# A change to a kernel

A Trainium2 kernel in raw Bass. Each change is traced through the code before it is run; then its result is given, and at the end why.

## The inputs

From the reference program:

~~~python
D_MODEL = 2048
BATCH = 1
SEQ = 256
DEPTH = 1
DEC_BATCH = 8
DEC_SEQ = 8
PAST_LEN = 2048
PAGE_SIZE = 128
SSM_EXPAND = 2
D_INNER = SSM_EXPAND * D_MODEL
SSM_HEAD_DIM = 64
SSM_HEADS = D_INNER // SSM_HEAD_DIM
SSM_GROUPS = 8
SSM_STATE = 128
SSM_CONV = 4
SSM_CHUNK = 128
XBC_DIM = D_INNER + 2 * SSM_GROUPS * SSM_STATE
SC_DIM = D_MODEL
SC_CONV = 3
D_FF = 5632
FFN_CONV = 3
PLE_DIM = 256
EPS = 1e-6
IN_SPLITS = (D_INNER, XBC_DIM, SSM_HEADS, SC_DIM, SC_DIM, SC_DIM, D_MODEL, D_MODEL)
IN_DIM = sum(IN_SPLITS)
kernel_name = "hybrid_ssd_shortconv_convffn_step"
_drawn_inputs = setup_inputs
def setup_inputs(seed: int = 0) -> dict:
    key = jax.random.key(seed)
    ks = iter(jax.random.split(key, 48))
    f32 = jnp.float32
    def nrm(shape, scale=1.0):
        return jax.random.normal(next(ks), shape, f32) * scale
    def gain(shape):
        return 1.0 + nrm(shape, 0.05)
    log_dt = jax.random.uniform(next(ks), (DEPTH, SSM_HEADS), f32,
                                minval=math.log(1e-3), maxval=math.log(1e-1))
    dt0 = jnp.exp(log_dt)
    dt_bias = dt0 + jnp.log(-jnp.expm1(-dt0))
    a_log = jnp.log(jax.random.uniform(next(ks), (DEPTH, SSM_HEADS), f32, minval=1.0, maxval=16.0))
    return {
        'x_prompt': nrm((BATCH, SEQ, D_MODEL)),
        'x_sample': nrm((DEC_BATCH, DEC_SEQ, D_MODEL)),
        'state_ssm': nrm((DEPTH, DEC_BATCH, SSM_HEADS, SSM_HEAD_DIM, SSM_STATE), 0.1),
        'state_ssm_conv': nrm((DEPTH, DEC_BATCH, SSM_CONV - 1, XBC_DIM)),
        'state_short_conv': nrm((DEPTH, DEC_BATCH, SC_CONV - 1, SC_DIM)),
        'state_ffn_conv': nrm((DEPTH, DEC_BATCH, FFN_CONV - 1, D_FF)),
        'p_prompt': nrm((DEPTH, BATCH, SEQ, PLE_DIM)),
        'p_sample': nrm((DEPTH, DEC_BATCH, DEC_SEQ, PLE_DIM)),
        'norm_mix': gain((DEPTH, D_MODEL)),
        'w_in': nrm((DEPTH, D_MODEL, IN_DIM), D_MODEL ** -0.5),
        'ssm_conv_w': nrm((DEPTH, SSM_CONV, XBC_DIM), 0.5),
        'ssm_conv_b': nrm((DEPTH, XBC_DIM), 0.02),
        'ssm_dt_bias': dt_bias,
        'ssm_a_log': a_log,
        'ssm_d': gain((DEPTH, SSM_HEADS)),
        'ssm_norm': gain((DEPTH, D_INNER)),
        'w_ssm_out': nrm((DEPTH, D_INNER, D_MODEL), D_INNER ** -0.5),
        'sc_conv_w': nrm((DEPTH, SC_CONV, SC_DIM), SC_CONV ** -0.5),
        'w_sc_out': nrm((DEPTH, SC_DIM, D_MODEL), SC_DIM ** -0.5),
        'w_o': nrm((DEPTH, D_MODEL, D_MODEL), D_MODEL ** -0.5),
        'norm_ffn': gain((DEPTH, D_MODEL)),
        'w_ffn_gate': nrm((DEPTH, D_MODEL, D_FF), D_MODEL ** -0.5),
        'w_ffn_up': nrm((DEPTH, D_MODEL, D_FF), D_MODEL ** -0.5),
        'ffn_conv_w': nrm((DEPTH, FFN_CONV, D_FF), FFN_CONV ** -0.5),
        'ffn_conv_b': nrm((DEPTH, D_FF), 0.02),
        'w_ffn_down': nrm((DEPTH, D_FF, D_MODEL), D_FF ** -0.5),
        'norm_ple': gain((DEPTH, D_MODEL)),
        'w_ple': nrm((DEPTH, PLE_DIM, D_MODEL), PLE_DIM ** -0.5),
        'w_ple_gate': nrm((DEPTH, D_MODEL, D_MODEL), D_MODEL ** -0.5),
        'norm_final': gain((D_MODEL,)),
    }
def setup_inputs(seed=0):
    import zlib
    import numpy as np
    out = dict(_drawn_inputs(seed))
    spreads = {}
    factors = {'ssm_d': 4.308, 'ffn_conv_b': 6.966, 'norm_ple': 8.0}
    for name, (base, spread) in spreads.items():
        noise = np.random.default_rng([zlib.crc32(name.encode()), seed]).standard_normal(out[name].shape)
        drawn = base * np.exp(spread * noise) if base else spread * noise
        out[name] = __import__('jax').numpy.asarray(drawn.astype(out[name].dtype))
    for name, factor in factors.items():
        out[name] = (out[name] * factor).astype(out[name].dtype)
    return out
~~~

## The kernel

This version passes the check below. Parts that the changes do not touch are left out, as marked.

~~~python
import concourse.bass as bass
from concourse import mybir
from contextlib import ExitStack
F32 = mybir.dt.float32
F32R = mybir.dt.float32r
ALU = mybir.AluOpType
ACT = mybir.ActivationFunctionType
P = 128
DM = 2048
SEQ = 256
NB, LB = 8, 8
NS = NB * LB
NT = SEQ + NS
DI = 4096
HEADS, HD, GROUPS, NST = 64, 64, 8, 128
HPG = HEADS // GROUPS
XBC = DI + 2 * GROUPS * NST
DFF = 5632
PLE = 256
EPS = 1e-6
KM = DM // P
K_X, K_SC, K_F = 4, 3, 3
# ... lines 23 to 30 left out
PW = 1024
RING = 4
AHEAD = 3
def padded(taps):
    first = SEQ + taps - 1
    step = LB + taps - 1
    return first, step, first + NB * step
PARAMS = {}
# ... lines 39 to 42 left out
    PARAMS[_name] = (_n, _rows)
    _n += _rows
N_PARAMS = _n
PARAM_BLOCKS = -(-N_PARAMS // P)
PARAM_SOURCE = {"cx": "ssm_conv_w", "cxb": "ssm_conv_b", "gy": "ssm_norm", "g1": "norm_mix",
                "cs": "sc_conv_w", "g2": "norm_ffn", "cf": "ffn_conv_w", "cfb": "ffn_conv_b",
                "g3": "norm_ple"}
# ... lines 50 to 55 left out
        self.per = sum(pieces_of(s) for s in steps)
# ... lines 57 to 63 left out
        head = x(0, 1, 2) + [("dtab", 0)] + x(3, 4, 5)
    else:
        head = x(0, 1) + [("norm", 0)] + x(2, 3, 4) + OUT8 + x(5)
# ... lines 67 to 90 left out
    Seg("ssm", 0, 0, 1, ssm_steps(True)),
    Seg("ssm", 0, 1, GROUPS, ssm_steps(False), "ssm"),
# ... lines 93 to 110 left out
def hybrid_decoder(nc, ins, outs, scratch):
    ctx = ExitStack()
    with ctx:
        def sem(name):
            return ctx.enter_context(nc.semaphore(name))
        def fixed(name, shape, dt=F32):
            return ctx.enter_context(nc.sbuf_tensor(name, shape, dt))
        def region():
            return ExitStack()
        raw = [fixed(f"raw{s}", [P, PW]) for s in range(RING)]
        whi = [fixed(f"whi{s}", [P, PW], F32R) for s in range(RING)]
        wlo = [fixed(f"wlo{s}", [P, PW], F32R) for s in range(RING)]
        n_hi = fixed("n_hi", [P, KM, NT], F32R)
        n_lo = fixed("n_lo", [P, KM, NT], F32R)
# ... lines 125 to 128 left out
        ident = fixed("ident", [P, P])
        ones = fixed("ones", [P, P])
        tri = fixed("tri", [P, P])
        after = fixed("after", [P, P])
        tri_s = fixed("tri_s", [NS, NS + NB])
        after_s = fixed("after_s", [NS, NS])
        ptab = fixed("ptab", [P, N_PARAMS])
# ... lines 136 to 139 left out
        rstd = fixed("rstd", [P, NT])
# ... lines 141 to 144 left out
        ssm = region()
        def s1(name, shape, dt=F32):
            return ssm.enter_context(nc.sbuf_tensor(name, shape, dt))
# ... lines 148 to 154 stand in the diff
            return pro.enter_context(nc.sbuf_tensor(name, shape, dt))
        xrow = s0("xrow", [P, 3, DM])
        xt0 = s0("xt0", [P, KM, NT])
# ... lines 158 to 165 stand in the diff
        zs = s1("zs", [P, 4, NT])
        xpad_mem = s1("xpad", [P, 2 * WX + 10])
        xpad = [xpad_mem[:, i * WX:i * WX + WX + 9] for i in range(2)]
        cv = s1("cv", [P, 2, WX])
# ... lines 170 to 186 left out
        gd = s1("gd", [P, 4])
        ssm.close()
        post = region()
        def s2(name, shape, dt=F32):
            return post.enter_context(nc.sbuf_tensor(name, shape, dt))
        acc_b = s2("acc_b", [P, KM, NT])
        xt = s2("xt", [P, KM, NT])
# ... lines 194 to 203 left out
        nt = s2("nt", [P, 2, 4, NT])
# ... lines 205 to 211 left out
        yrow = [free_b[:, 0:DM], free_b[:, DM:2 * DM], nt[:].rearrange("p a b c -> p (a b c)")[:, 0:DM]]
        gain_rows = s2("gain_rows", [P, DM])
# ... lines 214 to 226 stand in the diff
        WINDOW = NS - SHIFT * (NB - 1)
        N_CONSTS, DVE_LINKS = 8, {"ssm": 34, "sc": 8, "mix": 4, "ffn": 8, "ple": 4}
        flat3 = "p a b -> p (a b)"
        xst, sst = xstate[:].rearrange(flat3), sstate[:].rearrange(flat3)
# ... lines 231 to 237 stand in the diff
        N_PARAM_LOADS = 2 + sum(1 for row, rows in PARAMS.values() for b in range(PARAM_BLOCKS)
                                if max(row, b * P) < min(row + rows, b * P + P))
# ... lines 240 to 242 left out
        raw_loaded = [sem(f"raw_loaded{s}") for s in range(RING)]
        hi_split = sem("hi_split")
        lo_split = sem("lo_split")
# ... lines 246 to 251 left out
        x_loaded = [sem(f"x_loaded{i}") for i in range(4)]
        params_loaded, cols_loaded = sem("params_loaded"), sem("cols_loaded")
        ident_ready, consts_ready, zeroed = sem("ident_ready"), sem("consts_ready"), sem("zeroed")
        x_turned, x_kept_a, x_kept_v = sem("x_turned"), sem("x_kept_a"), sem("x_kept_v")
# ... lines 256 to 261 stand in the diff
        dt_turned, a_kept, dt_sums, dt_decay, heads_ready = (
            sem("dt_turned"), sem("a_kept"), sem("dt_sums"), sem("dt_decay"), sem("heads_ready"))
# ... lines 264 to 292 left out
        def wait(eng, s, value):
            if not isinstance(value, int) or value > 0:
                eng.wait_ge(s, value)
        def first_piece(seg, it):
            return seg.piece0 + (it - seg.start) * seg.per
        def at(i, n=1, size=1):
            return slice(i * size, (i + n) * size) if isinstance(i, int) else bass.ds(i * size, n * size)
# ... lines 300 to 312 left out
        def walk(eng, visit, own=None, links=None):
# ... lines 314 to 373 left out
        def tail_blocks():
            for table, first, rows, _ in TAILS:
                flat = table[:].rearrange("p i k t -> p (i k t)")
# ... lines 377 to 383 left out
        def tail_stores():
            for _, first, rows, name in TAILS:
                n_prompt = rows // (NB + 1)
                for out_name, lo, hi in ((name + "_prompt", 0, n_prompt), (name + "_sample", n_prompt, rows)):
                    dst = outs[out_name][0].rearrange("b k (t f) -> (b k t) f", f=P)
# ... lines 389 to 409 left out
        def _(sp):
            x_rows = ins["x_prompt"][0].rearrange("(c p) d -> p c d", p=P)
            for i in range(4):
                cols = slice(i * DM // 4, (i + 1) * DM // 4)
# ... lines 414 to 429 stand in the diff
                    slot = (seg.piece0 + pos) % RING
                    if pos % 2 == 0:
                        wait(sp, lo_split, base + pos + 1 - RING + 1)
# ... lines 433 to 440 stand in the diff
            sp.wait_ge(tails_stored, 16 * len(list(tail_stores())))
            sp.wait_ge(y_stored, 16 * 3)
        def raw_count(seg, it, pos):
            return 16 * ((seg.piece0 + pos) // RING + 1) + 16 * (seg.per // RING) * (it - seg.start)
# ... lines 445 to 456 left out
                pos += pieces_of(step)
        @block.scalar
# ... lines 459 to 475 stand in the diff
                    wait(act, multiplied, n - RING + 1)
                    activate(whi[slot][:], raw[slot][:], copy).then_inc(hi_split, 1)
            def load_pair(g, q):
                row = (HPG * g + 2 * q) * HD
# ... lines 480 to 506 stand in the diff
                activate(dst, xt[:, 2 * i:2 * i + 2, :], ACT.Square).then_inc(sq_ready, 1)
            def last_squares(it, half):
                i = 2 * it + half
                act.wait_ge(ple_added, 2 * i + 2)
                act.wait_ge(sq_added, ADDED[4] + i)
                activate(sq_pair[half], final[:, 2 * half:2 * half + 2, :], ACT.Square).then_inc(sq_ready, 1)
# ... lines 513 to 516 left out
            def fin(seg, it, j, outs_end):
# ... lines 518 to 521 left out
                activate(c_hi[:, j, :], chunk[:, j, :], copy).then_inc(c_hi_ready, 1)
            def silu_x(g, i):
                act.wait_ge(conv_done, 6 * g + i + 1)
                wait(act, yg_ready, 4 * (g - 1) + (i + 1 if i < 4 else 4))
                dst = xs[:, i, :] if i < 4 else bc[:, i - 4, :]
                activate(dst[:, 0:SEQ], prompt_of(cv[:, i % 2], K_X), ACT.Silu)
                activate(dst[:, SEQ:NT].rearrange("p (b l) -> p b l", l=LB), samples_of(cv[:, i % 2], K_X),
                         ACT.Silu).then_inc(xs_ready, 1)
            def tasks(seg, it, step, pos, outs_end):
# ... lines 531 to 543 stand in the diff
                        act.dma_start(fsrow[:, 0:5, :], ffn_past[0:5 * P].rearrange("(r p) f -> p r f", p=P)
                                      ).then_inc(ftab_loaded, 16)
# ... lines 546 to 550 left out
                    if j == 5:
                        act.wait_ge(pe_kept, 1)
                        activate(peT_hi[:], pef, copy).then_inc(pe_hi, 1)
                    squares(2, j)
                elif kind == "out" and seg.name == "ffnend":
# ... lines 556 to 561 left out
                    if j == 6:
                        act.wait_ge(tail_kept, N_TAIL_BLOCKS)
                        for dst, src in tail_stores():
                            act.dma_start(dst, src).then_inc(tails_stored, 16)
                    if j == 7:
                        with nc.allow_non_contiguous_dma(reason="one row to all partitions"):
                            act.dma_start(gain_rows[:], ins["norm_final"].rearrange("(a n) -> a n", a=1)
                                          .broadcast_to([P, DM])).then_inc(gains_loaded, 16)
                    squares(3, j)
                elif kind == "rms":
                    rms(j)
# ... lines 573 to 579 stand in the diff
                    activate(heads_tab[:, :, 3:5, :].rearrange("p g c h -> p c g h"),
                             ps[:, 5, 0:2 * HEADS].rearrange("p (c g h) -> p c g h", c=2, g=GROUPS), ACT.Exp)
                    activate(heads_tab[0:NS, :, 5, :],
                             ps[0:NS, 5, 2 * HEADS:3 * HEADS].rearrange("p (g h) -> p g h", g=GROUPS), ACT.Exp)
                    activate(heads_tab[:, :, 12, :],
                             ps[:, 6, 0:HEADS].rearrange("p (g h) -> p g h", g=GROUPS), ACT.Exp).then_inc(dt_decay, 1)
                elif kind == "unit" and step[1] == "x":
                    act.wait_ge(multiplied, pw(seg, it, pos + 1))
# ... lines 588 to 594 stand in the diff
                    unit_ps = ps[:, j % 2, :]
                    activate(prompt_of(xpad[j % 2], K_X, K_X - 1), unit_ps[:, 0:SEQ], copy)
                    activate(samples_of(xpad[j % 2], K_X, K_X - 1),
                             unit_ps[:, SEQ:NT].rearrange("p (b l) -> p b l", l=LB), copy).then_inc(xpad_filled, 1)
                    if j:
                        silu_x(g, j - 1)
                elif kind == "unit" and step[1] == "z":
                    if j == 0:
                        silu_x(g, 5)
                        wait(act, vs_done, g)
# ... lines 605 to 610 left out
                elif kind == "ssd2":
                    for quad in range(5):
                        act.wait_ge(q_min, 5 * g + quad + 1)
                        part = wm[:, quad, :] if quad < 4 else wm[0:NS, quad, :]
# ... lines 615 to 692 left out
                elif kind == "end":
# ... lines 694 to 697 left out
                    for c in range(2):
                        act.wait_ge(y_gained, 3 * (KM // 4 - 1))
                        part = yrow[c][:, 0:DM - 512]
                        activate(part, part, copy, scale=rms_t[:, c:c + 1]).then_inc(y_scaled_a, 1)
                    for c in range(3):
# ... lines 703 to 706 left out
                        dst = (outs["y_prompt"][0, c * P:(c + 1) * P, :] if c < 2
# ... lines 708 to 713 left out
        def _(dve):
            own = Own(dve, dve_own)
            v = nc.vector
            tt, ts, stt = v.tensor_tensor, v.tensor_scalar, v.scalar_tensor_tensor
            MUL, ADD, SUB = ALU.mult, ALU.add, ALU.subtract
            def split_lo(seg, it, step, pos):
                for slot, n, p_ in split_steps(seg, it, step, pos):
                    dve.wait_ge(hi_split, n + 1)
                    tt(wlo[slot][:], raw[slot][:], whi[slot][:].bitcast(F32), SUB).then_inc(lo_split, 1)
            def mean_square(n):
                dve.wait_ge(sq_summed, SUMS[n])
# ... lines 725 to 747 stand in the diff
                tt(c_lo[:, j, :], chunk[:, j, :], c_hi[:, j, :].bitcast(F32), SUB).then_inc(c_ready, 1)
            def taps(dst, pad, weights, bias, n):
                own(ts(dst, pad[:, 0:n], weights[0], bias, MUL, ADD) if bias is not None
# ... lines 751 to 768 left out
            def quad_min(g, quad):
# ... lines 770 to 772 left out
                for i in range(n):
                    h = (4 * (quad % 2) if quad < 4 else 0) + i
                    last = ts(wm[0:rows, quad, i * width:(i + 1) * width],
                              ps[0:rows, bank, i * width:(i + 1) * width],
                              hcol[0:rows, 6 + c, h:h + 1], 0.0, SUB, ALU.min)
                last.then_inc(q_min, 1)
            def tasks(seg, it, step, pos, outs_end):
# ... lines 780 to 808 stand in the diff
                    own(ts(w[3], w[2], 2.0, None, ADD))
                    own(v.reciprocal(w[3], w[3]))
                    own(tt(w[3], w[2], w[3], MUL))
# ... lines 812 to 819 left out
                    ts(w[1], w[0], hvec[:, 2:3], -1.0, MUL, MUL).then_inc(dt_done, 1)
# ... lines 821 to 989 left out
                elif kind == "end":
                    dve.wait_ge(sq_summed, SUMS[4])
                    for rows, cols in ((P, slice(0, 2)), (NS, slice(2, 3))):
                        mean = rms_t[0:rows, cols]
# ... lines 994 to 997 left out
                    for c in range(3):
                        rows = P if c < 2 else NS
                        scale = rms_t[0:rows, c:c + 1]
                        if c == 2:
                            dve.wait_ge(y_gained, 3 * (KM // 4 - 1))
                            part = yrow[c][0:rows, 0:DM - 512]
# ... lines 1004 to 1011 left out
        def _(pool):
            g_ = nc.gpsimd
# ... lines 1014 to 1022 left out
            g_.affine_select(out=after[:], in_=after[:], compare_op=ALU.is_gt, fill=0.0, base=0,
                             pattern=[[-1, P]], channel_multiplier=1).then_inc(consts_ready, 1)
            own = Own(pool, pool_own)
# ... lines 1026 to 1033 left out
            own(g_.affine_select(out=last8, in_=last8, compare_op=ALU.is_ge, fill=0.0, base=LB - 1,
                                 pattern=[[LB, NB]], channel_multiplier=-1))
            own(g_.affine_select(out=tri_s[:, 0:NS], in_=tri_s[:, 0:NS], compare_op=ALU.is_ge, fill=0.0, base=0,
# ... lines 1037 to 1042 stand in the diff
                wait(pool, before, tile_n - 1)
                g_.tensor_copy(samples_of(pad, taps, 0, taps - 1),
                               state[:, :, at(t)].rearrange("p (b k) a -> p b (k a)", b=NB)).then_inc(past, 1)
# ... lines 1046 to 1049 left out
            def tasks(seg, it, step):
                kind, j = step[0], step[-1]
                g = it if seg.name == "ssm" else GROUPS
# ... lines 1053 to 1059 stand in the diff
                                g_.memset(xpad[i][:, 0:K_X - 1], 0.0)
                        wait(pool, conv_done, 6 * g)
                        conv_tab = ptab[:, PARAMS["cx"][0]:PARAMS["cx"][0] + (K_X + 1) * (XBC // P)].rearrange(
# ... lines 1063 to 1069 left out
                                  xpast, xtail_kept, j, 6 * g + j, conv_done)
                    if j == 2:
# ... lines 1072 to 1079 stand in the diff
                    wait(pool, f_ready, 4 * g)
                    gy = PARAMS["gy"][0]
                    g_.tensor_copy(gnrm[:], ptab[:, at(gy + 4 * g, 4)]).then_inc(gnrm_ready, 1)
                elif kind == "pair":
                    pool.wait_ge(ea_exp, 2 * g + j // 2 + 1)
                    pool.wait_ge(h0_loaded[j % 2], 16 * (2 * g + j // 2 + 1))
                    wait(pool, hn_stored[j % 2], 16 * (2 * g + j // 2))
                    for half in range(2):
                        b = slice(4 * half, 4 * half + 4)
                        g_.tensor_tensor(hn[j % 2][:, b, :], h0[j % 2][:, b, :],
                                         ea[:, j, P + NS + 4 * half:P + NS + 4 * half + 4].unsqueeze(2)
                                         .broadcast_to([P, 4, P]), ALU.mult).then_inc(hd_done, 1)
# ... lines 1092 to 1145 left out
        def _(pe):
            mm, turn = nc.tensor.matmul, nc.tensor.transpose
# ... lines 1148 to 1151 left out
            def piece_ready(seg, it, pos):
                wait(pe, lo_split, first_piece(seg, it) + pos + 1)
                return (seg.piece0 + pos) % RING
            def token_rows(c):
                return slice(c * P, c * P + (P if c < 2 else NS))
            def bank_free(seg, it, step):
                kind, j = step[1], step[-1]
                g = it
                early = seg.start == 0 and j < 2
# ... lines 1161 to 1166 stand in the diff
                        wait(pe, z_ready, 4 * g)
                    else:
                        wait(pe, xpad_filled, 6 * g + j - 1)
# ... lines 1170 to 1231 left out
            def rms_sum(n):
# ... lines 1233 to 1235 left out
                last.then_inc(sq_summed, 1)
            def turn_rows(it):
                pe.wait_ge(ple_added, 4 * it)
                for c in range(3):
                    rows = P if c < 2 else NS
# ... lines 1241 to 1253 stand in the diff
                    for n in range(6):
                        rows = P if n < 5 else 64
                        last = turn(ps[:, 2 + n // 4, (n % 4) * P:(n % 4) * P + rows], fsrow[0:rows, n, :],
# ... lines 1257 to 1287 left out
            def tasks(seg, it, step, pos):
                kind, j = step[0], step[-1]
# ... lines 1290 to 1316 stand in the diff
                        pe.wait_ge(out_added, 8 * (seg.chunk0 + it - 1) + j - 1)
                    slot = piece_ready(seg, it, pos)
# ... lines 1319 to 1323 left out
                    for t in range(2):
                        for kk in range(4):
                            cols = slice(kk * 256 + t * P, kk * 256 + t * P + P)
# ... lines 1327 to 1329 left out
                elif kind == "ple":
# ... lines 1331 to 1339 left out
                    for t in range(4):
                        if j % 2 and t == 3:
                            pe.wait_ge(var_ready, 2 + j // 2)
                        for kk in range(2):
                            cols = slice(kk * 512 + t * P, kk * 512 + t * P + P)
                            last = three(ps[:, 4 * (j % 2) + t, 0:NT], whi[slot][:, cols], wlo[slot][:, cols],
                                         peT_hi[:, kk, :], peT_lo[:, kk, :], kk == 0, kk == 1)
                    last.then_inc(multiplied, 1)
# ... lines 1348 to 1353 stand in the diff
                            rows = P if c < 2 else NS
                            last = turn(ps[0:rows, bank, c * HEADS:(c + 1) * HEADS], wm[0:HEADS, i, token_rows(c)],
                                        ident[0:HEADS, 0:HEADS])
# ... lines 1357 to 1365 left out
                    mm(ps[:, 6, 0:HEADS], ones[:], dta(1, P), start=False, stop=True).then_inc(dt_sums, 1)
# ... lines 1367 to 1389 left out
                elif kind == "ssd2":
# ... lines 1391 to 1399 left out
                    for half in range(2):
                        for i in range(2):
                            q = 2 * half + i
                            c0 = i * (P + NS + NB)
                            for h in range(2):
                                dst = ps[h * HD:(h + 1) * HD, 6 + half, :]
# ... lines 1406 to 1491 left out
def kernel(**inputs):
# ... lines 1493 to 1497 left out
    arrays, ins, outs = {}, {}, {}
# ... lines 1499 to 1501 left out
        ins[name] = nc.dram_tensor(f"in_{name}", a.shape, _mybir.dt.from_np(a.dtype), kind="ExternalInput").ap()
    for name, shape in _OUTS:
        outs[name] = nc.dram_tensor(f"out_{name}", shape, F32, kind="ExternalOutput").ap()
    scratch = nc.dram_tensor("residual", (P, KM, NT), F32, kind="Internal").ap()
# ... lines 1506 to 1508 left out
~~~

## The check

Each version is built for the chip and then run in the instruction-level simulator with its race detector on. The run must end, and the outputs must be finite and agree with the reference within bounds. A version can fail by a data race, a semaphore race, a deadlock, NaN or inf, wrong values, a read of memory that it has not written, or a refusal by the build. The simulator fills memory that was never written with NaN and refuses most reads of bytes that still belong to an earlier tile.

## Change 1, to the kernel above

~~~diff
--- before.py
+++ after.py
@@ -148,7 +148,7 @@
         N_KC = 13
         heads_tab = s1("heads_tab", [P, GROUPS, N_KC, HPG])
         hvec = s1("hvec", [HEADS, 3])
-        dcol = s1("dcol", [P, HEADS // 2])
+        drow = s1("drow", [P, HEADS])
         xstate = s1("xstate", [P, NB * (K_X - 1), XBC // P])
         pro = region()
         def s0(name, shape, dt=F32):
@@ -158,8 +158,14 @@
         prow = s0("prow", [P, PARAM_BLOCKS, P])
         xsrow = s0("xsrow", [P, 9, P])
         ssrow = s0("ssrow", [P, 2, P])
-        sq0 = s0("sq0", [P, 2, 4, NT])
-        nt0 = s0("nt0", [P, 2, 4, NT])
+        xg = s0("xg", [P, KM, NT])
+        sq_a = s0("sq_a", [P, 512])
+        sq_v = s0("sq_v", [P, 512])
+        ssq = s0("ssq", [P, 3, 4])
+        ms = s0("ms", [P, 3])
+        rcol = s0("rcol", [P, 3])
+        grow = s0("grow", [KM, P])
+        g1col = s0("g1col", [P, KM])
         pro.close()
         xs = s1("xs", [P, 4, NT])
         bc = s1("bc", [P, 2, NT])
@@ -214,13 +220,14 @@
         rms_t = s2("rms_t", [P, 3])
         post.close()
         ps = ctx.enter_context(nc.psum_tensor("ps", [P, 8, 512], F32))
-        RMS_BANK, VS_BANK, DT_BANK = (None, 3, 7, 7, 7), 2, 7
+        RMS_BANK, VS_BANK, DT_BANK = (None, 6, 7, 7, 7), 2, 7
+        X_BANKS = 6
         final = chunk
         sq_pair = [sig_b[:], cmul[:]]
-        SQUARES = (None, 0, 4, 12, 20)
+        SQUARES = (None, 0, 0, 8, 16)
         ADDED = (None, 0, 0, 7, 14)
         OUTS_BEFORE = (None, 0, 8 * C_F, 8 * (C_F + N_F))
-        SUMS = (None, 4, 5, 6, 7)
+        SUMS = (None, 0, 1, 2, 3)
         QUADS = ((0, 7), (0, 2), (1, 3), (1, 4), (2, 5))
         HN_BANKS = (7, 2)
         SHIFT = 3
@@ -231,7 +238,7 @@
         TAB_COPIES = [(ptab[:, 0:512], 512), (ptab[:, 512:N_PARAMS], N_PARAMS - 512),
                       (xst[:, 0:512], 512), (xst[:, 512:1024], 512), (xst[:, 1024:1152], 128),
                       (sst[:, 0:256], 256)]
-        TAB_BANKS = (0, 1, 2, 4, 5, 6)
+        TAB_BANKS = (2, 3, 4, 5, 6, 1)
         TAB_SOURCES = [[(prow[:, b, :], P) for b in range(4)], [(prow[0:N_PARAMS - 512, 4, :], N_PARAMS - 512)],
                        [(xsrow[:, b, :], P) for b in range(4)], [(xsrow[:, b, :], P) for b in range(4, 8)],
                        [(xsrow[:, 8, :], P)], [(ssrow[:, b, :], P) for b in range(2)]]
@@ -256,6 +263,8 @@
         tab_turned, tab_kept = sem("tab_turned"), sem("tab_kept")
         x_saved, x_back = sem("x_saved"), sem("x_back")
         sq_ready, sq_added = sem("sq_ready"), sem("sq_added")
+        g1_loaded, g1_turned, g1_kept = sem("g1_loaded"), sem("g1_turned"), sem("g1_kept")
+        xsq_a, xsq_v, rstd_spread = sem("xsq_a"), sem("xsq_v"), sem("rstd_spread")
         sq_summed, var_ready, ysum_ready = sem("sq_summed"), sem("var_ready"), sem("ysum_ready")
         rstd_ready, n_full, n_hi_ready, n_ready = sem("rstd_ready"), sem("n_full"), sem("n_hi_ready"), sem("n_ready")
         dt_min, dt_exp, a_exp, dt_done = sem("dt_min"), sem("dt_exp"), sem("a_exp"), sem("dt_done")
@@ -414,16 +423,6 @@
                 sp.dma_start(xrow[:, 0:2, cols], x_rows[:, :, cols]).then_inc(x_loaded[i], 16)
                 sp.dma_start(xrow[0:NS, 2, cols], ins["x_sample"].rearrange("b l d -> (b l) d")[:, cols]
                              ).then_inc(x_loaded[i], 16)
-            for block_i in range(PARAM_BLOCKS):
-                for name, (row, rows) in PARAMS.items():
-                    lo, hi = max(row, block_i * P), min(row + rows, block_i * P + P)
-                    if lo < hi:
-                        src = ins[PARAM_SOURCE[name]]
-                        src = src if len(src.shape) == 1 else src[0]
-                        flat = src.rearrange("k n -> (k n)") if len(src.shape) == 2 else src
-                        sp.dma_start(prow[lo - block_i * P:hi - block_i * P, block_i, :],
-                                      flat[(lo - row) * P:(hi - row) * P].rearrange("(r f) -> r f", f=P)
-                                      ).then_inc(params_loaded, 16)
             def visit(seg, it):
                 base = first_piece(seg, it)
                 for pos, block_of_w, width in pieces(seg, it):
@@ -433,8 +432,13 @@
                         sp.sem_inc(loads_let_go, 1)
                     sp.dma_start(raw[slot][:].rearrange("p (k n) -> p k n", n=width),
                                  block_of_w).then_inc(raw_loaded[slot], 16)
+                    if seg.name == "ssm" and seg.start == 0 and pos == 0:
+                        sp.dma_start(xsrow[:], ins["state_ssm_conv"][0].rearrange("b k (t f) -> (b k t) f", f=P)
+                                     .rearrange("(r p) f -> p r f", p=P)).then_inc(params_loaded, 16)
+                        sp.dma_start(ssrow[:], ins["state_short_conv"][0].rearrange("b k (t f) -> (b k t) f", f=P)
+                                     .rearrange("(r p) f -> p r f", p=P)).then_inc(params_loaded, 16)
             walk(sp, visit)
-            sp.wait_ge(x_saved, 16)
+            sp.wait_ge(x_saved, 16 * 4)
             sp.wait_ge(hfin_stored, 16 * GROUPS)
             for i in range(2):
                 sp.wait_ge(hn_stored[i], 16 * GROUPS * 2)
@@ -459,17 +463,17 @@
         def _(act):
             own = Own(act, act_own)
             copy, activate = ACT.Copy, nc.scalar.activation
-            act.dma_start(xsrow[:], ins["state_ssm_conv"][0].rearrange("b k (t f) -> (b k t) f", f=P)
-                          .rearrange("(r p) f -> p r f", p=P)).then_inc(params_loaded, 16)
-            act.dma_start(ssrow[:], ins["state_short_conv"][0].rearrange("b k (t f) -> (b k t) f", f=P)
-                          .rearrange("(r p) f -> p r f", p=P)).then_inc(params_loaded, 16)
-            with nc.allow_non_contiguous_dma(reason="a few columns of one value per head"):
-                act.dma_start(hvec[:, 0:1], ins["ssm_dt_bias"][0].rearrange("(h a) -> h a", a=1)).then_inc(cols_loaded, 16)
-                act.dma_start(hvec[:, 1:2], ins["ssm_a_log"][0].rearrange("(h a) -> h a", a=1)).then_inc(cols_loaded, 16)
-                for half in range(2):
-                    d_half = ins["ssm_d"].rearrange("a (q two) -> two a q", two=2)[half]
-                    act.dma_start(dcol[half * HD:half * HD + HD, :],
-                                  d_half.broadcast_to([HD, HEADS // 2])).then_inc(cols_loaded, 16)
+            act.dma_start(grow[:], ins["norm_mix"][0].rearrange("(r f) -> r f", f=P)).then_inc(g1_loaded, 16)
+            for block_i in range(PARAM_BLOCKS):
+                for name, (row, rows) in PARAMS.items():
+                    lo, hi = max(row, block_i * P), min(row + rows, block_i * P + P)
+                    if lo < hi:
+                        src = ins[PARAM_SOURCE[name]]
+                        src = src if len(src.shape) == 1 else src[0]
+                        flat = src.rearrange("k n -> (k n)") if len(src.shape) == 2 else src
+                        act.dma_start(prow[lo - block_i * P:hi - block_i * P, block_i, :],
+                                      flat[(lo - row) * P:(hi - row) * P].rearrange("(r f) -> r f", f=P)
+                                      ).then_inc(params_loaded, 16)
             def split_hi(seg, it, step, pos):
                 for slot, n, p_ in split_steps(seg, it, step, pos):
                     wait(act, raw_loaded[slot], raw_count(seg, it, p_))
@@ -480,27 +484,44 @@
                 act.dma_start(h0[q % 2][:], ins["state_ssm"][0].rearrange("b h p n -> (h p) b n")[at(row, P)]
                               ).then_inc(h0_loaded[q % 2], 16)
             def rms(n):
-                if n == 1:
-                    for h in range(4):
-                        wait(act, x_kept_v, 2 * h + 2)
-                        wait(act, x_kept_a, 2 * h + 2)
-                        wait(act, sq_summed, h - 1)
-                        activate(sq0[:, h % 2], xt0[:, 4 * h:4 * h + 4, :], ACT.Square).then_inc(sq_ready, 1)
-                    for i in range(AHEAD):
-                        act.wait_ge(raw_loaded[i], 16)
-                        activate(whi[i][:], raw[i][:], copy).then_inc(hi_split, 1)
                 act.wait_ge(var_ready, n)
                 activate(rstd[:], var[:], ACT.Sqrt).then_inc(rstd_ready, 1)
                 if n in (2, 3):
                     keep_ple(2 * n - 3)
                 for h in range(4):
                     act.wait_ge(n_full, 4 * (n - 1) + h + 1)
-                    activate(n_hi[:, 4 * h:4 * h + 4, :], (nt0 if n == 1 else nt)[:, h % 2], copy
-                             ).then_inc(n_hi_ready, 1)
+                    activate(n_hi[:, 4 * h:4 * h + 4, :], nt[:, h % 2], copy).then_inc(n_hi_ready, 1)
+            def first_split(i):
+                act.wait_ge(raw_loaded[i], 16)
+                activate(whi[i][:], raw[i][:], copy).then_inc(hi_split, 1)
+            def start():
+                act.wait_ge(consts_ready, 1)
+                activate(rcol[:, 0:1], ones[:, 0:1], ACT.Sqrt)
+                for i in range(4):
+                    act.wait_ge(x_loaded[i], 32)
+                    wait(act, xsq_a, i)
+                    activate(sq_a[:], xrow[:, 1, i * 512:(i + 1) * 512], ACT.Square,
+                             accum_out=ssq[:, 1, i:i + 1]).then_inc(xsq_a, 1)
+                    if i == 0:
+                        act.wait_ge(g1_kept, 1)
+                    if i == 3:
+                        act.wait_ge(var_ready, 1)
+                        activate(rcol[:, 0:2], ms[:, 0:2], ACT.Sqrt)
+                        activate(rcol[0:NS, 2:3], ms[0:NS, 2:3], ACT.Sqrt).then_inc(rstd_ready, 1)
+                    for k in range(4 * i, 4 * i + 4):
+                        act.wait_ge(x_turned, k + 1)
+                        activate(xg[:, k, :], ps[:, k % X_BANKS, 0:NT], copy, scale=g1col[:, k:k + 1]).then_inc(x_kept_a, 1)
+                first_split(0)
+                first_split(1)
+                for h in range(4):
+                    act.wait_ge(n_full, h + 1)
+                    activate(n_hi[:, 4 * h:4 * h + 4, :], xg[:, 4 * h:4 * h + 4, :], copy).then_inc(n_hi_ready, 1)
+                    if h == 0:
+                        first_split(2)
             def squares(n, i):
                 act.wait_ge(out_added, OUTS_BEFORE[n] - 8 + i + 1)
                 if i == 0:
-                    act.wait_ge(sq_summed, SUMS[n - 1])
+                    wait(act, sq_summed, SUMS[n - 1])
                 if i >= 3:
                     act.wait_ge(sq_added, ADDED[n] + i - 2)
                 dst = sq_sum[:] if i == 0 else sq_pair[i % 2]
@@ -531,13 +552,7 @@
                 kind, j = step[0], step[-1]
                 g = it if seg.name == "ssm" else GROUPS
                 if kind == "start":
-                    for k in range(0, KM, 2):
-                        act.wait_ge(x_turned, k + 1)
-                        activate(xt0[:, k, :], ps[:, k % 8, 0:NT], copy).then_inc(x_kept_a, 1)
-                    act.wait_ge(x_kept_v, 8)
-                    act.wait_ge(x_kept_a, 8)
-                    act.dma_start(scratch, xt0[:]).then_inc(x_saved, 16)
-                    rms(1)
+                    start()
                 elif kind == "out" and seg.name == "mixend":
                     if j == 0:
                         act.wait_ge(f_ready, 4 * C_F)
@@ -573,7 +588,7 @@
                 elif kind == "unit" and step[1] == "dt":
                     act.wait_ge(dt_min, 1)
                     activate(wm[0:HEADS, 2, 0:NT], wm[0:HEADS, 1, 0:NT], ACT.Exp).then_inc(dt_exp, 1)
-                    act.wait_ge(cols_loaded, 16 * 4)
+                    act.wait_ge(cols_loaded, 16 * 3)
                     activate(hvec[:, 2:3], hvec[:, 1:2], ACT.Exp).then_inc(a_exp, 1)
                 elif kind == "dtab":
                     act.wait_ge(dt_sums, 1)
@@ -588,7 +603,8 @@
                     wait(act, conv_done, 6 * g + j - 1)
                     wait(act, xtail_kept, 6 * g + j - 1)
                     if seg.start == 0 and j == 0:
-                        act.wait_ge(x_saved, 16)
+                        act.wait_ge(x_saved, 16 * 4)
+                        act.wait_ge(tab_kept, len(TAB_COPIES))
                     if j == 0:
                         load_pair(g, 0)
                         load_pair(g, 1)
@@ -725,23 +741,68 @@
                 own(ts(var[:], ps[:, RMS_BANK[n], 0:NT], 1.0 / DM, EPS, MUL, ADD))
                 v.reciprocal(var[:], var[:]).then_inc(var_ready, 1)
             def rms(n):
-                src, full = (xt0, nt0) if n == 1 else (xt, nt)
                 gain = PARAMS[f"g{n}"][0]
                 dve.wait_ge(rstd_ready, n)
                 def gained(h):
                     wait(dve, n_ready, 4 * (n - 1) + h - 1)
                     for q in range(4):
                         k = 4 * h + q
-                        last = stt(full[:, h % 2, q, :], src[:, k, :], ptab[:, gain + k:gain + k + 1], rstd[:], MUL, MUL)
+                        last = stt(nt[:, h % 2, q, :], xt[:, k, :], ptab[:, gain + k:gain + k + 1], rstd[:], MUL, MUL)
                     last.then_inc(n_full, 1)
                 def lower(h):
                     dve.wait_ge(n_hi_ready, 4 * (n - 1) + h + 1)
-                    tt(n_lo[:, 4 * h:4 * h + 4, :], full[:, h % 2], n_hi[:, 4 * h:4 * h + 4, :].bitcast(F32),
+                    tt(n_lo[:, 4 * h:4 * h + 4, :], nt[:, h % 2], n_hi[:, 4 * h:4 * h + 4, :].bitcast(F32),
                        SUB).then_inc(n_ready, 1)
                 for h in range(4):
                     gained(h)
                     if h:
                         lower(h - 1)
+                lower(3)
+            def start():
+                dve.wait_ge(g1_turned, 1)
+                v.tensor_copy(g1col[:], ps[:, 7, 0:KM]).then_inc(g1_kept, 1)
+                for i in range(4):
+                    cols = slice(i * 512, (i + 1) * 512)
+                    dve.wait_ge(x_loaded[i], 32)
+                    for n, (c, rows) in enumerate(((0, P), (2, NS))):
+                        part = xrow[0:rows, c, cols]
+                        wait(dve, xsq_v, 2 * i + n)
+                        stt(sq_v[0:rows], part, 1.0, part, MUL, MUL, accum_out=ssq[0:rows, c, i:i + 1]).then_inc(xsq_v, 1)
+                    if i == 3:
+                        dve.wait_ge(xsq_a, 4)
+                        dve.wait_ge(xsq_v, 8)
+                        for rows, of in ((P, slice(0, 2)), (NS, slice(2, 3))):
+                            mean = ms[0:rows, of]
+                            own(v.reduce_sum(mean, ssq[0:rows, of, :], axis=mybir.AxisListType.X))
+                            own(ts(mean, mean, 1.0 / DM, EPS, MUL, ADD))
+                            last = v.reciprocal(mean, mean)
+                        last.then_inc(var_ready, 1)
+                    for k in range(4 * i, 4 * i + 4):
+                        dve.wait_ge(x_turned, k + 1)
+                        v.tensor_copy(xt0[:, k, :], ps[:, k % X_BANKS, 0:NT]).then_inc(x_kept_v, 1)
+                def first_split(n):
+                    dve.wait_ge(hi_split, n + 1)
+                    tt(wlo[n][:], raw[n][:], whi[n][:].bitcast(F32), SUB).then_inc(lo_split, 1)
+                def scaled(h):
+                    part = xg[:, 4 * h:4 * h + 4, :]
+                    tt(part, part, ps[:, RMS_BANK[1], 0:NT].unsqueeze(1).broadcast_to([P, 4, NT]), MUL
+                       ).then_inc(n_full, 1)
+                def lower(h):
+                    dve.wait_ge(n_hi_ready, h + 1)
+                    tt(n_lo[:, 4 * h:4 * h + 4, :], xg[:, 4 * h:4 * h + 4, :],
+                       n_hi[:, 4 * h:4 * h + 4, :].bitcast(F32), SUB).then_inc(n_ready, 1)
+                first_split(0)
+                first_split(1)
+                dve.wait_ge(x_kept_a, KM)
+                dve.wait_ge(rstd_spread, 1)
+                scaled(0)
+                scaled(1)
+                lower(0)
+                scaled(2)
+                lower(1)
+                first_split(2)
+                scaled(3)
+                lower(2)
                 lower(3)
             def fin(seg, it, j):
                 dve.wait_ge(c_hi_ready, 4 * (seg.chunk0 + it) + j + 1)
@@ -780,29 +841,19 @@
                 kind, j = step[0], step[-1]
                 g = it if seg.name == "ssm" else GROUPS
                 if kind == "start":
-                    for k in range(1, KM, 2):
-                        dve.wait_ge(x_turned, k + 1)
-                        v.tensor_copy(xt0[:, k, :], ps[:, k % 8, 0:NT]).then_inc(x_kept_v, 1)
-                    for n, (dst, rows_of) in enumerate(TAB_COPIES):
-                        dve.wait_ge(tab_turned, n + 1)
-                        v.tensor_copy(dst, ps[:, TAB_BANKS[n], 0:rows_of]).then_inc(tab_kept, 1)
-                    dve.wait_ge(tab_kept, len(TAB_COPIES))
-                    dve.wait_ge(x_kept_v, KM // 2)
-                    dve.wait_ge(x_kept_a, KM // 2)
-                    mean_square(1)
-                    for n in range(AHEAD):
-                        dve.wait_ge(hi_split, n + 1)
-                        tt(wlo[n][:], raw[n][:], whi[n][:].bitcast(F32), SUB).then_inc(lo_split, 1)
-                    rms(1)
+                    start()
                 elif kind == "rsum":
                     mean_square(j)
                 elif kind == "rms":
                     rms(j)
                 elif kind == "unit" and step[1] == "dt":
+                    for n, (dst, rows_of) in enumerate(TAB_COPIES):
+                        dve.wait_ge(tab_turned, n + 1)
+                        v.tensor_copy(dst, ps[:, TAB_BANKS[n], 0:rows_of]).then_inc(tab_kept, 1)
                     w = [wm[0:HEADS, i, 0:NT] for i in range(5)]
                     dve.wait_ge(multiplied, pw(seg, it, pos + 1))
-                    dve.wait_ge(cols_loaded, 16 * 4)
-                    dve.wait_ge(x_saved, 16)
+                    dve.wait_ge(cols_loaded, 16 * 3)
+                    dve.wait_ge(x_saved, 16 * 4)
                     own(ts(w[0], ps[0:HEADS, DT_BANK, 0:NT], hvec[:, 0:1], None, ADD))
                     stt(w[1], w[0], -1.0, w[0], MUL, ALU.min).then_inc(dt_min, 1)
                     dve.wait_ge(dt_exp, 1)
@@ -1037,6 +1088,13 @@
                                  pattern=[[1, NS]], channel_multiplier=-1))
             g_.affine_select(out=after_s[:], in_=after_s[:], compare_op=ALU.is_gt, fill=0.0, base=0,
                              pattern=[[-1, NS]], channel_multiplier=1).then_inc(consts_ready, 1)
+            with nc.allow_non_contiguous_dma(reason="one value per head"):
+                pool.dma_start(hvec[:, 0:1], ins["ssm_dt_bias"][0].rearrange("(h a) -> h a", a=1)).then_inc(cols_loaded, 16)
+                pool.dma_start(hvec[:, 1:2], ins["ssm_a_log"][0].rearrange("(h a) -> h a", a=1)).then_inc(cols_loaded, 16)
+            pool.dma_start(drow[:], ins["ssm_d"].broadcast_to([P, HEADS])).then_inc(cols_loaded, 16)
+            for i in range(4):
+                pool.wait_ge(x_kept_v, 4 * i + 4)
+                pool.dma_start(scratch[:, 4 * i:4 * i + 4, :], xt0[:, 4 * i:4 * i + 4, :]).then_inc(x_saved, 16)
             g_.memset(heads_tab[:], 0.0).then_inc(zeroed, 1)
             g_.memset(acc_a[:], 0.0).then_inc(zeroed, 1)
             def past_and_last(pad, taps, state, tail, t, filled, past, kept, j, tile_n, before):
@@ -1053,7 +1111,7 @@
                 if kind == "unit" and step[1] == "x":
                     if j == 0:
                         if seg.start == 0:
-                            pool.wait_ge(x_saved, 16)
+                            pool.wait_ge(x_saved, 16 * 4)
                             pool.wait_ge(n_ready, 4)
                             pool.wait_ge(tab_kept, len(TAB_COPIES))
                             for i in range(2):
@@ -1072,8 +1130,10 @@
                         wait(pool, yg_ready, 4 * g)
                         if seg.start == 0:
                             pool.wait_ge(heads_ready, 1)
-                            pool.wait_ge(cols_loaded, 16 * 4)
-                        g_.tensor_copy(gd[:], dcol[:, at(4 * g, 4)])
+                            pool.wait_ge(cols_loaded, 16 * 3)
+                        for half in range(2):
+                            of_half = drow[half * HD:half * HD + HD, :].rearrange("p (q two) -> p two q", two=2)[:, half, :]
+                            g_.tensor_copy(gd[half * HD:half * HD + HD, :], of_half[:, at(4 * g, 4)])
                         g_.tensor_copy(hcol[:].rearrange("p a b -> p (a b)"),
                                        heads_tab[:, at(g)].rearrange("p a k h -> p (a k h)")).then_inc(hcol_ready, 1)
                 elif kind == "ssd1":
@@ -1161,6 +1221,8 @@
                 if kind == "dt":
                     return DT_BANK
                 if kind == "x":
+                    if early and j:
+                        pe.wait_ge(tab_kept, len(TAB_COPIES))
                     if j == 0:
                         wait(pe, z_ready, 4 * g - 1)
                     elif j == 1:
@@ -1241,13 +1303,6 @@
                     for m in range(4):
                         last = turn(ps[0:rows, 4 + c, m * P:(m + 1) * P], final[:, m, token_rows(c)], ident[:])
                     last.then_inc(y_turned, 1)
-            def rms_first():
-                for h in range(4):
-                    pe.wait_ge(sq_ready, h + 1)
-                    for q in range(4):
-                        last = mm(ps[:, RMS_BANK[1], 0:NT], ones[:], sq0[:, h % 2, q, :],
-                                  start=h + q == 0, stop=h + q == 6)
-                    last.then_inc(sq_summed, 1)
             def turn_inputs(j):
                 if j == 3:
                     pe.wait_ge(ftab_loaded, 32)
@@ -1290,27 +1345,37 @@
                 g = it if seg.name == "ssm" else GROUPS
                 if kind == "start":
                     pe.wait_ge(ident_ready, 2)
+                    pe.wait_ge(g1_loaded, 16)
+                    turn(ps[:, 7, 0:KM], grow[:], ident[0:KM, 0:KM]).then_inc(g1_turned, 1)
                     for k in range(KM):
                         if k % 4 == 0:
                             pe.wait_ge(x_loaded[k // 4], 32)
-                        if k >= 8:
-                            pe.wait_ge(x_kept_v if k % 2 else x_kept_a, (k - 8) // 2 + 1)
+                        if k >= X_BANKS:
+                            pe.wait_ge(x_kept_v, k - X_BANKS + 1)
+                            pe.wait_ge(x_kept_a, k - X_BANKS + 1)
                         for c in range(3):
                             rows = P if c < 2 else NS
-                            last = turn(ps[:, k % 8, c * P:c * P + rows], xrow[0:rows, c, k * P:(k + 1) * P],
+                            last = turn(ps[:, k % X_BANKS, c * P:c * P + rows], xrow[0:rows, c, k * P:(k + 1) * P],
                                         ident[0:rows, 0:rows])
                         last.then_inc(x_turned, 1)
-                    pe.wait_ge(consts_ready, N_CONSTS)
-                    pe.wait_ge(params_loaded, 16 * N_PARAM_LOADS)
-                    pe.wait_ge(x_kept_v, KM // 2)
-                    pe.wait_ge(x_kept_a, KM // 2)
-                    for n, sources in enumerate(TAB_SOURCES):
-                        for m, (src, rows) in enumerate(sources):
-                            last = turn(ps[:, TAB_BANKS[n], m * P:m * P + rows], src, ident[0:rows, 0:rows])
-                        last.then_inc(tab_turned, 1)
-                    rms_first()
+                    pe.wait_ge(rstd_ready, 1)
+                    for c in range(3):
+                        rows = P if c < 2 else NS
+                        last = mm(ps[:, RMS_BANK[1], token_rows(c)], rcol[0:rows, c:c + 1].broadcast_to([rows, P]),
+                                  ident[0:rows, 0:rows], start=True, stop=True)
+                    last.then_inc(rstd_spread, 1)
                 elif kind == "unit":
+                    if step[1] == "dt":
+                        pe.wait_ge(g1_kept, 1)
                     unit(seg, it, step, pos)
+                    if step[1] == "dt":
+                        pe.wait_ge(params_loaded, 16 * N_PARAM_LOADS)
+                        pe.wait_ge(x_kept_v, KM)
+                        pe.wait_ge(x_kept_a, KM)
+                        for n, sources in enumerate(TAB_SOURCES):
+                            for m, (src, rows) in enumerate(sources):
+                                last = turn(ps[:, TAB_BANKS[n], m * P:m * P + rows], src, ident[0:rows, 0:rows])
+                            last.then_inc(tab_turned, 1)
                 elif kind == "out":
                     pe.wait_ge(c_ready, 4 * (seg.chunk0 + it))
                     if j >= 2:
@@ -1348,6 +1413,7 @@
                 elif kind == "rsum":
                     rms_sum(j)
                 elif kind == "dtab":
+                    pe.wait_ge(consts_ready, N_CONSTS)
                     pe.wait_ge(dt_done, 1)
                     for bank, i in ((2, 0), (3, 1)):
                         for c in range(3):
~~~

### Trace

1. Diff inventory, in order.
 - `dcol` becomes `drow` [P, 64].
 - `sq0`/`nt0` go; `xg`, `sq_a`, `sq_v`, `ssq`, `ms`, `rcol`, `grow`, `g1col` join `pro`.
 - `RMS_BANK[1]` is 6, `X_BANKS` is 6, `SQUARES`/`SUMS` shrink by 4, `TAB_BANKS` is (2,3,4,5,6,1).
 - New semaphores: g1_*, `xsq_a`, `xsq_v`, `rstd_spread`.
 - SP: parameter loads leave, `xsrow`/`ssrow` loads follow the first weight piece of the first ssm segment, `x_saved` becomes 64.
 - ACT: loads `grow` and `prow`; new `start()`; `cols_loaded` 48; x unit also waits `tab_kept`.
 - DVE: new `start()`; table copies move into the dt unit.
 - Pool: `hvec`, `drow`, four `scratch` stores; `gd` copied in halves.
 - PE: g1 turn in bank 7, six-bank x turns, `rstd_spread` matmuls, table turns after dt, `consts_ready` moved to dtab.

2. Space. Removed: 2·(2·4·320·4) = 20480 B. Added: `xg` 20480, `sq_a`+`sq_v` 4096, `ssq` 48, `ms`+`rcol` 24, `grow` 512, `g1col` 64, giving 4744 B net in `pro`; `drow` adds 128 B. `pro` shares its room with the other ssm buffers, and whole totals are left out. No overflow can be derived.

3. Do the x turns deadlock? PE turns k=0..5 freely; k=6 needs both kept counts at 1, k=15 needs both at 10. ACT keeps k=0..3 after `g1_kept`, which needs `g1_turned`, the first PE act. At i=3 ACT squares, then waits `var_ready` 1; DVE gives it after `xsq_a` 4 and `xsq_v` 8. ACT has raised `xsq_a` to 4 before that wait and kept 12 tiles, so PE can reach k=15 and DVE can pass its i=2 keeps. `rstd_ready` follows, ACT keeps 12..15, PE spreads. No cycle.

4. Bank reuse: k=6 writes bank 0, read by both ACT and DVE for k=0; `pe.wait_ge(x_kept_v, k - X_BANKS + 1)` and its ACT twin both reach 1 first. Write against read is ordered. Both engines, however, read `ps[:, k % X_BANKS, 0:NT]` with no order between them; formerly they took odd and even k. The Trainium skill's PSUM page says ScalarE-read with VectorE-read on one bank and quadrant raises a collision on silicon. Is that a failure of this check? Nothing is written, so the values are the same in either order, and whether the detector counts read pairs is not shown. This stays an open risk.

5. Mean squares. `ssq[:, 1, i]` comes from ACT; c=0 and c=2 from DVE, the latter on 64 rows. `wait(dve, xsq_v, 2 * i + n)` gives 0,1,...,7, so each rewrite of `sq_v` follows the last. The reduction reads `ssq[0:P, 0:2, :]` and `ssq[0:64, 2:3, :]`, all written. The three dependent operations carry `own`, except the final reciprocals. The first reciprocal has no increment; the second, later on the strict-FIFO VectorE queue with `own` links between, raises `var_ready`. ACT then reads 128×2 and 64×1 values only. No NaN enters.

6. `rcol` warm-up reads `ones` after `consts_ready` 1. The memset of `ones` is in left-out lines, so its place among the 8 increments cannot be checked. Its result is overwritten by the i=3 Sqrt on the same engine, after `wait(act, xsq_a, 3)`.

7. Spread: `lhsT` is `rcol` broadcast [rows, P], `rhs` is `ident` [rows, rows], so out[p, t] = rcol[t]. Columns are 0..127, 128..255, 256..319 of bank 6. Three `start=True` matmuls clear bits, not data, and no group accumulates; earlier columns keep their values. PE waits `rstd_ready` 1, after all three `rcol` columns are written.

8. `scaled(h)`: one PSUM input, one SBUF input, legal on VectorE. It waits `x_kept_a` 16 and `rstd_spread`. xg = x·g1·rstd, with ms inverted and then square-rooted: the right norm. Order: scaled 0, 1, lower 0, scaled 2, lower 1, first_split 2, scaled 3, lower 2, 3. ACT: two splits, n_hi 0, split 2, n_hi 1, 2, 3. `lower(0)` needs `n_hi_ready` 1, met by `n_full` 1; first_split(2) needs `hi_split` 3, raised right after n_hi 0. Final counts: `hi_split` 3, `lo_split` 3, `n_ready` 4, as before.

9. Counters: four fewer `sq_ready` and `sq_summed`. `SQUARES` (0,0,8,16) and `SUMS` (0,1,2,3) match, and `squares(2, 0)` now uses `wait`, which skips 0. `rstd_ready` and `var_ready` still rise by 1 in stage 1.

10. Table turns: are banks 2..6 and 1 free? PE waits both kept counts at 16. Bank 6 was read by `scaled(3)`, which precedes `n_ready` 4. The dt operand waits are left out, but dt contracts over all of n. X unit 0 uses bank 0, outside `TAB_BANKS`; unit 1 uses bank 1 and waits `tab_kept` 6 through `if early and j`. dtab writes banks 2, 3 after `dt_done`, later on DVE than the copies. Bank 7: PE waits `g1_kept` before dt.

11. Overlaid bytes: who overwrites `prow`/`xsrow` before the turns? DVE writes `wm` only after `tab_turned` 6; Pool's `xpad` and ACT's h0 loads wait `tab_kept` 6 and `x_saved` 64. `xt0` is read by four stores, all counted. The last `xg` reads lie before `n_ready` 4. `heads_tab` and `drow` precede `pro`, so Pool's early writes touch neither.

12. The removed DVE wait on `tab_kept`: DVE's `rms` reads `ptab`. ACT waits `tab_kept` before filling `xpad`, and DVE's conv needs `xpad_filled`, so visibility is closed by that chain.

13. DMA counts: `params_loaded` keeps 2 + the parameter pieces, waited at the full total. `cols_loaded` has 3 loads, waited at 48. SP's extra loads fire once: `seg.start == 0 and pos == 0`. ACT's parameter DMAs wait for nothing.

14. `gd`: `drow` viewed as (q two), half selected, gives d[2q+half] on rows half·64..+63, as `dcol` did. Both copies precede `hcol_ready` on Pool, with start partitions 0 and 64. Each core copies its own partitions. `ssm_d` is (1, 64) and broadcasts to [128, 64] with a contiguous last dim.

15. Weighing: no cycle, unwritten read or miscount was found. The riskiest new access is ACT and DVE reading one x bank together; reuse of that bank by PE is closed by the two kept waits, while the read pair would fail only if the detector counts reads as a bank conflict. The expected result is a pass, with B as the alternative.

Verdict before the run: it passes the check (chance of passing: 73 in 100).

### Result

The version failed with a data race.

~~~text
PsumBankConflict: PSUM bank conflict (core 0): Activation READ(ps) and the earlier DVE READ(ps) both use PSUM bank 0, partitions 0-31, and nothing orders them: the earlier instruction is DVE instruction #4 and engine Activation is only synchronized with DVE instructions through #1.
Prior Instruction I-3295 : DVE TensorCopy wait:S[x_turned]>=1 out=[dt.float32@xt0_set:[[5120, 128], [1, 320]]] in=[dt.float32@ps_set:[[4096, 128], [1, 320]]]  update:S[x_kept_v]++1
Current Instruction I-1249 : ACT Activation wait:S[x_turned]>=1 out=[dt.float32@xg_set:[[5120, 128], [1, 320]]] in=[dt.float32@ps_set:[[4096, 128], [1, 320]], 0, dt.float32@g1col_set:[[16, 128], [1, 1]], 0] func=ActivationFunctionType.Copy  update:S[x_kept_a]++1
~~~

## Trying a fix

Step 4 found this read pair. In the message, `Activation READ(ps)` and the DVE read share bank 0, partitions 0-31, after only `x_turned` 1. Each ACT read needs DVE's same tile finished first: `x_kept_v` at `k + 1`, for all sixteen k. PE already orders bank reuse.

~~~diff
--- before.py
+++ after.py
@@ -511,4 +511,5 @@
                     for k in range(4 * i, 4 * i + 4):
                         act.wait_ge(x_turned, k + 1)
+                        act.wait_ge(x_kept_v, k + 1)
                         activate(xg[:, k, :], ps[:, k % X_BANKS, 0:NT], copy, scale=g1col[:, k:k + 1]).then_inc(x_kept_a, 1)
                 first_split(0)
~~~

DVE's read of tile k now precedes ACT's; its next read of that bank follows PE's write, which waits for `x_kept_a`. No cycle appears: DVE keeps 0 to 11 before waiting for `xsq_a` 4, and ACT raises that before needing `x_kept_v` 13. No count or space changes. The remaining risk is a fault the first one hid, chiefly the overlaid buffers and left-out lines of the moved table work. Chance of passing: 77 in 100.

The patched version failed with a data race.

~~~text
RaceCondition: Serialization hazard (Pool instruction with Q7 core 4 reading SBUF partitions 64-79 then Pool instruction with Q7 core 0 reading SBUF partitions 64-79): the earlier instruction is Pool instruction #42 and engine Pool is only synchronized with Pool instructions through #41 when the current instruction issues; two Q7 cores both reading, or both writing, the same 16 SBUF partitions at the same time can corrupt data and hang the Pool engine (seen on trn2 hardware). Make the Pool engine wait for the earlier instruction's completion before it issues the current one.
Earlier instruction:
I-5760 :  PL TensorCopy wait:S[xpast]>=3 out=[dt.float32@xtail_set+2:[[1296, 128], [48, 27]]] in=[dt.float32@xpad_set+256:[[704, 128], [11, 9], [1, 3]]]  update:S[xtail_kept]++1
Current instruction:
[cut]
~~~

### A second try, on top of the first

The bank conflict is gone; a Pool hazard that it hid now shows. The earlier instruction is Pool #42, the full-width `xtail` copy, whose core 4 reads partitions 64-79. The current one is cut, but is likely change 1's `drow` copy for half 1: it starts at partition 64, so core 0 reads 64-79, while Pool has waited only through #41. `xtail_kept` counts one per x tile, and the message's `xpast` 3 is tile 2 of group 0, so its completion is `6 * g + 3`. The next instruction, the full-width `hcol` copy, has the same slip towards half 1, in writes and reads. With the halves kept, a repair can put Pool waits on both sides; a new semaphore raised by half 1 serves the second and leaves the loop's `Own` counts alone.

~~~diff
--- before.py
+++ after.py
@@ -266,4 +266,5 @@
         g1_loaded, g1_turned, g1_kept = sem("g1_loaded"), sem("g1_turned"), sem("g1_kept")
         xsq_a, xsq_v, rstd_spread = sem("xsq_a"), sem("xsq_v"), sem("rstd_spread")
+        gd_kept = sem("gd_kept")
         sq_summed, var_ready, ysum_ready = sem("sq_summed"), sem("var_ready"), sem("ysum_ready")
         rstd_ready, n_full, n_hi_ready, n_ready = sem("rstd_ready"), sem("n_full"), sem("n_hi_ready"), sem("n_ready")
@@ -1133,7 +1134,10 @@
                             pool.wait_ge(heads_ready, 1)
                             pool.wait_ge(cols_loaded, 16 * 3)
+                        pool.wait_ge(xtail_kept, 6 * g + 3)
                         for half in range(2):
                             of_half = drow[half * HD:half * HD + HD, :].rearrange("p (q two) -> p two q", two=2)[:, half, :]
-                            g_.tensor_copy(gd[half * HD:half * HD + HD, :], of_half[:, at(4 * g, 4)])
+                            last = g_.tensor_copy(gd[half * HD:half * HD + HD, :], of_half[:, at(4 * g, 4)])
+                        last.then_inc(gd_kept, 1)
+                        pool.wait_ge(gd_kept, g + 1)
                         g_.tensor_copy(hcol[:].rearrange("p a b -> p (a b)"),
                                        heads_tab[:, at(g)].rearrange("p a k h -> p (a k h)")).then_inc(hcol_ready, 1)
~~~

Pool starts the halves only after its `xtail` copy has completed, and the `hcol` copy only after half 1. The halves touch disjoint partitions, so no pair of cores meets between them. Both waits name increments issued earlier on Pool, so no cycle arises; `gd_kept` reaches 1 to 8 over eight groups. The risks are one more semaphore, the count of `xtail_kept`, which rests partly on left-out lines, and later faults not yet reached. Chance of passing: 80 in 100.

The patched version passed the check.

The run confirms both cures under the simulator; the patched version was not run on a chip. Each added order is needed somewhere, though half 0 of `gd` also waits without need. Given up is the two engines' freedom to read one x tile at the same time. The count `6 * g + 3` rests partly on left-out lines 1046 to 1049, and the run bears it out. The patch leaves no further printed place to mend.

## Why change 1 failed

Two engines on one PSUM bank and quadrant need an order, reads against reads included: the Trainium skill's PSUM page measured it. Before the change, even k went to ACT and odd k to DVE over eight banks, so each bank had one reader in this phase. A chip would be harmed whenever the reads overlap: the page measured `PSUM_COLLISION` and mostly wrong data for this pair.

The second rule is about Pool. Its Q7 cores are counted from the start partition of the operand, and consecutive Pool instructions are no barrier between cores. Two cores must not read, or write, the same 16 partitions at once; the message reports that hazard from trn2 hardware. Before the change, `g_.tensor_copy(gd[:], dcol[:, at(4 * g, 4)])` was full width like its neighbours, so each core met only its own partitions. This kernel on a chip: not run.

The trace in hindsight. Step 4 reached the right pair and then misjudged it. It argued "Nothing is written, so the values are the same in either order". The PSUM page it cited denies this: colliding readers mostly return wrong data. It also left open whether read pairs count, although that page includes reads against reads. Listing the waits settles it. At k = 0 ACT has `consts_ready`, `x_loaded`, `g1_kept` and `x_turned`; DVE has `g1_turned`, `x_loaded`, its own `xsq_v` and `x_turned`. None orders one read behind the other, so step 15 should have ranked the pair as the finding.

Step 14 hid the second fault. It noted "start partitions 0 and 64" and concluded "Each core copies its own partitions". That holds for half 0 and fails for half 1, where cores 0 to 3 serve partitions 64 to 127, which cores 4 to 7 serve in the full-width copies on either side. Each neighbour needed a completion wait, which the patched version adds.

To carry over. When a change makes ScalarE and VectorE both read a PSUM bank in the same 32-partition quadrant, where one engine read before, look for a wait that orders the two reads; a shared producer semaphore does not, and reads alone already conflict on trn2. When a Pool instruction starts at another partition than its neighbours, recount which core serves each partition, and look for a completion wait towards each neighbour in which a different core reads, or writes, the same 16 partitions.
